# A change to a kernel

A Trainium2 kernel in raw Bass for eight cores. Each change is traced through the code before it is run; then its result is given, and at the end why.

## The inputs

From the reference program:

~~~python
D_MODEL = 1024
BATCH = 8
SEQ = 4096
DEPTH = 1
ATTN_WIDTH = D_MODEL // 2
HGRN_WIDTH = D_MODEL - ATTN_WIDTH
MIX_WIDTH = ATTN_WIDTH + HGRN_WIDTH
ATTN_HEAD_DIM = 64
ATTN_HEADS = ATTN_WIDTH // ATTN_HEAD_DIM
HGRN_EXPAND = 128
HGRN_HEADS = HGRN_WIDTH // HGRN_EXPAND
DILATED_PATTERNS = ((128, 1), (512, 4), (2048, 16))
ATTN_BLOCK = 128
ROPE_THETA = 500000.0
ROPE_DIMS = ATTN_HEAD_DIM // 4
HGRN_CHUNK = 64
NORM_EPS = 1e-6
IN_COLS = 4 * ATTN_WIDTH + 4 * HGRN_WIDTH
def setup_inputs(seed: int = 0) -> dict:
    key = jax.random.key(seed)
    ks = jax.random.split(key, 10)
    x = jax.random.normal(ks[0], (BATCH, SEQ, D_MODEL), jnp.float32)
    offset = jax.random.randint(ks[1], (BATCH, 1), 0, 4096, dtype=jnp.int32)
    positions = (offset + jnp.arange(SEQ, dtype=jnp.int32)[None, :]).astype(jnp.int32)
    w_in = jax.random.normal(ks[2], (DEPTH, D_MODEL, IN_COLS), jnp.float32) * D_MODEL ** -0.5
    w_out = jax.random.normal(ks[3], (DEPTH, MIX_WIDTH, D_MODEL), jnp.float32) * MIX_WIDTH ** -0.5
    mix_norm_w = 1.0 + 0.02 * jax.random.normal(ks[4], (DEPTH, D_MODEL), jnp.float32)
    attn_out_norm_w = 1.0 + 0.02 * jax.random.normal(ks[5], (DEPTH, ATTN_WIDTH), jnp.float32)
    hgrn_out_norm_w = 1.0 + 0.02 * jax.random.normal(ks[6], (DEPTH, HGRN_WIDTH), jnp.float32)
    hgrn_lb_raw = 0.1 * jax.random.normal(ks[7], (DEPTH + 1, HGRN_WIDTH), jnp.float32)
    final_norm_w = 1.0 + 0.02 * jax.random.normal(ks[8], (D_MODEL,), jnp.float32)
    return {"x": x, "positions": positions, "w_in": w_in, "w_out": w_out,
            "mix_norm_w": mix_norm_w, "attn_out_norm_w": attn_out_norm_w,
            "hgrn_out_norm_w": hgrn_out_norm_w, "hgrn_lb_raw": hgrn_lb_raw,
            "final_norm_w": final_norm_w}
~~~

## The kernel

This version passes the check below. Parts that the changes do not touch are left out, as marked.

~~~python
import contextlib
import numpy as np
import concourse.bass as bass
import concourse.mybir as mybir
from concourse.bass_utils import run_bass_kernel_spmd
F32 = mybir.dt.float32
BF16 = mybir.dt.bfloat16
I32 = mybir.dt.int32
AF = mybir.ActivationFunctionType
ALU = mybir.AluOpType
D = 1024
EPS = 1e-6
# ... lines 13 to 22 left out
C_AW = 8
# ... lines 24 to 34 left out
def _const_table():
    c = np.zeros((128, NCST), np.float32)
    p = np.arange(128)
    half = 8
# ... lines 39 to 52 left out
def build(S=4096):
# ... lines 54 to 56 left out
    x_d = nc.dram_tensor("x", [S, D], F32, kind="ExternalInput").ap()
    pos_d = nc.dram_tensor("pos", [128, S // 16], I32, kind="ExternalInput").ap()
    win_d = nc.dram_tensor("w_in", [D, 4096], F32, kind="ExternalInput").ap()
    wout_d = nc.dram_tensor("w_out", [D, D], F32, kind="ExternalInput").ap()
# ... lines 61 to 64 left out
    v_d = nc.dram_tensor("v_scr", [S, 768], BF16, kind="Internal").ap()
    sg_d = nc.dram_tensor("sg_scr", [4, 128, S], BF16, kind="Internal").ap()
    yh_d = nc.dram_tensor("yh_scr", [4, 128, S], BF16, kind="Internal").ap()
    cs_t = nc.dram_tensor("cs_scr", [2, 8, S], F32, kind="Internal")
    cs_d = cs_t.ap()
    x_v = x_d.rearrange("(n j p) d -> n p j d", j=4, p=128)
    out_v = out_d.rearrange("(n j p) d -> n p j d", j=4, p=128)
    win_v = win_d.rearrange("(dc p) c -> p dc c", p=128)
    wout_v = wout_d.rearrange("(mc p) c -> mc p c", p=128)
    yh_v = yh_d.rearrange("h p t -> p h t")
    rot_v = qk_d.rearrange("b (h e) t -> (b h) e t", h=2)
    c1, c2, c3 = _split_2pi()
    H4 = range(4)
    stack = contextlib.ExitStack()
    with stack:
        def sem(name):
            return stack.enter_context(nc.semaphore(name))
        def pool_of(st_):
            def sb(name, shape, dt):
                return st_.enter_context(nc.sbuf_tensor(name, list(shape), dt))
# ... lines 85 to 87 left out
        sb, _ = pool_of(stack)
        CST = sb("CST", [128, 32], F32)
# ... lines 90 to 92 left out
        sb, ps = pool_of(ph)
        KINDS = ("F", "Q", "V", "aq", "ak", "av", "G", "ag")
        WCOL = {"F": 2560, "Q": 2048, "V": 3072, "G": 3584, "aq": 0, "ak": 512, "av": 1024, "ag": 1536}
        W = {k: sb("W_" + k, [128, 8, 512], BF16) for k in KINDS}
# ... lines 97 to 132 left out
        Y1 = [sb(f"Y1_{h}", [128, 512], F32) for h in H4]
# ... lines 134 to 152 left out
        tpi = Y1[0].bitcast(I32)[:, 0:256]
        cosc, sinc = LNR[0][:, 0:256], LNR[1][:, 0:256]
        ph.close()
# ... lines 156 to 180 stand in the diff
        Rrb = sb("Rrb", [128, 512], F32)
        Y1b = sb("Y1b", [128, 512], F32)
        sgl = [sb(f"sgl{i}", [128, 512], BF16) for i in range(2)]
        yT = sb("yT", [128, 4, S], BF16)
        WO = sb("WO", [128, 8, 1024], BF16)
        wso = sb("wso", [128, 1024], F32)
        fnw = sb("fnw_sb", [128, D], F32)
        yhl = [sb(f"yhl{i}", [128, 4, 512], BF16) for i in range(2)]
# ... lines 189 to 193 left out
        pO = [ps(f"pO{i}", [128, 2, 512], F32) for i in range(2)]
        bs.close()
        NZ = 6
        cs = contextlib.ExitStack()
        sb, ps = pool_of(cs)
        zt = [sb(f"zt{i}", [128, 1024], F32) for i in range(NZ)]
# ... lines 200 to 220 left out
        s_xt = [sem(f"xt{j}") for j in H4]
# ... lines 222 to 251 left out
        s_sum = sem("sum")
# ... lines 253 to 267 left out
        s_RO = sem("RO")
        s_roo = sem("roo")
        s_AM = sem("AM")
# ... lines 271 to 278 stand in the diff
        s_mskD = sem("mskD")
        s_mskP = sem("mskP")
        s_pv = sem("pv")
        s_ev = sem("ev")
        s_sgl = [sem(f"sgl{i}") for i in range(2)]
        s_SQY = sem("SQY")
        s_pU = sem("pU")
        s_LNRb = sem("LNRb")
        s_Rrb = sem("Rrb")
        s_Y1b = sem("Y1b")
        s_yT = sem("yT")
        s_wso = sem("wso")
        s_WO = sem("WO")
        s_fnw = sem("fnw")
        s_yhl = [sem(f"yhl{i}") for i in range(2)]
        s_zt = [sem(f"zt{i}") for i in range(NZ)]
        s_pc = sem("pc")
# ... lines 296 to 300 left out
        s_out = [sem(f"out{i}") for i in range(NZ)]
# ... lines 302 to 306 left out
        for h in H4:
            SLOT["F", h] = 2 * h
            SLOT["Q", h] = 2 * h + 1
        for n, k in enumerate(("V", "aq", "ak", "av", "G", "ag")):
            for u in H4:
# ... lines 312 to 316 left out
        PIECES = [(k, m) for k in KINDS for m in H4]
# ... lines 318 to 322 left out
        def sp_p(e):
            e.dma_start(out=CST[:], in_=cst_d[:, 0:32]).then_inc(s_cst, 16)
# ... lines 325 to 417 left out
        def pe_p(e):
# ... lines 419 to 422 left out
            def proj(st, k, u, evicted):
# ... lines 424 to 432 left out
                for dc in range(8):
                    if k in ("V", "av"):
                        ins = e.matmul(out=pp[b][:], lhsT=act[:, dc, u * 128:(u + 1) * 128], rhs=W[k][:, dc, :], start=(dc == 0), stop=(dc == 7))
                    else:
                        ins = e.matmul(out=pp[b][:], lhsT=W[k][:, dc, u * 128:(u + 1) * 128], rhs=act[:, dc, :], start=(dc == 0), stop=(dc == 7))
                ins.then_inc(s_pj, 1)
            def x_tr(st, j):
# ... lines 440 to 443 left out
                for dc in range(8):
                    ins = e.transpose(out=ptr[:, dc * 128:(dc + 1) * 128], in_=hn[n % 2][:, dc * 128:(dc + 1) * 128], identity=identb[:])
# ... lines 446 to 454 left out
            def intra(st, h):
# ... lines 456 to 462 left out
                for a in range(0, 512, 128):
                    m, b = a + 64, a + 128
                    ins = e.matmul(out=pa[:, m:b], lhsT=kinv[i % 2][:, a:b], rhs=qdec[:, h, m:b], start=True, stop=True)
                ins.then_inc(s_pa, 1)
            def state_in(st, h):
# ... lines 468 to 472 left out
                for c in H4:
                    ins = e.matmul(out=pkv[:, c, :], lhsT=kT[i % 2][:, c, :], rhs=Vt[:, c, h * 128:(h + 1) * 128], start=True, stop=True)
                ins.then_inc(s_pkv, 1)
            def outputs(st, h):
# ... lines 477 to 482 left out
                for j in H4:
                    js = slice(j * 128, (j + 1) * 128)
                    e.matmul(out=po[b][:, js], lhsT=Vt[:, j, h * 128:(h + 1) * 128], rhs=attm[b][:, j, :], start=(j == 0), stop=False)
                    ins = e.matmul(out=po[b][:, js], lhsT=stB[b][:, j, :], rhs=qdec[:, h, js], start=False, stop=(j == 3))
# ... lines 487 to 554 left out
        def act_p(e):
# ... lines 556 to 592 left out
            def weights(n):
                k, m = PIECES[n]
                e.wait_ge(s_wst[n % NW], 16 * (n // NW + 1))
                e.activation(out=W[k][:, 2 * m + 1, :], in_=wst[n % NW][:, 1, :], func=AF.Copy, scale=CST[:, C_G + 2 * m + 1:C_G + 2 * m + 2]).then_inc(s_WA, 1)
            def state_b(st, h):
# ... lines 598 to 601 left out
                for c in H4:
                    if c:
                        e.wait_ge(s_U, 4 * i + c)
                    src = stC[:, h, :] if c == 0 else stS[i % 2][:, c - 1, :]
                    e.activation(out=stB[i % 2][:, c, :], in_=src, func=AF.Copy, scale=gt[:, h, c:c + 1]).then_inc(s_stB, 1)
# ... lines 607 to 618 left out
            def values_a(st, j):
# ... lines 620 to 625 left out
                dst = bass.AP(vst[n % 2], 0, [[768, 128], [192, 4], [128, 2], [1, 64]])
                e.activation(out=dst, in_=t.rearrange("p (c h e) -> p c h e", c=4, h=2), func=AF.Copy).then_inc(s_vst, 1)
            def first_keys_queries():
                for b in range(2):
                    e.wait_ge(s_qo[b], 16 * NST)
                    e.wait_ge(s_ko[b], 16 * NST)
                    e.wait_ge(s_vo[b], 16 * NST)
# ... lines 633 to 644 stand in the diff
                    e.wait_ge(s_E1, i - 2)
                    e.wait_ge(s_Mt, 2 * (i - 2))
                e.wait_ge(s_TH, i + 1)
                e.activation(out=CUM[i % 3][:], in_=TH[:, h, :], func=AF.Ln, scale=lbA[:, h:h + 1], bias=lbB[:, h:h + 1]).then_inc(s_LF, 1)
            def decays(st, h):
# ... lines 650 to 653 left out
                e.activation(out=E2[i % 2][:], in_=CUM[i % 3][:], func=AF.Exp, scale=-1.0, bias=lnA[:, h:h + 1]).then_inc(s_E2, 1)
# ... lines 655 to 668 left out
            def square(st, h):
# ... lines 670 to 673 left out
                e.activation(out=SQ[:], in_=po[i % 2][:], func=AF.Square).then_inc(s_SQ, 1)
            def norm(st, h):
# ... lines 676 to 681 left out
                e.activation(out=LNR[i % 2][:], in_=pa[:], func=AF.Ln, scale=1.0 / 128, bias=eps_ap).then_inc(s_LNR, 1)
                e.wait_ge(s_LNR, i + 1)
                e.activation(out=LNR[i % 2][:], in_=LNR[i % 2][:], func=AF.Exp, scale=-0.5).then_inc(s_Rr, 1)
            e.wait_ge(s_tmp4, 1)
            e.activation(out=tmp4b[:], in_=tmp4[:], func=AF.Tanh, scale=0.5).then_inc(s_tmp4b, 1)
# ... lines 687 to 771 left out
        def dve_p(e):
# ... lines 773 to 814 left out
            def values(st, j):
                n = 4 * st + j
                e.wait_ge(s_pj, gidx(st, "V", j) + 1)
                if st:
                    e.wait_ge(s_po, 4 * st)
                e.tensor_copy(out=Vt[:, j, :], in_=bank_of(st, "V", j)[:]).then_inc(s_Vt, 1)
# ... lines 821 to 858 left out
            def states(st, h):
# ... lines 860 to 864 left out
                for c in H4:
                    src = stC[:, h, :] if c == 0 else stS[i % 2][:, c - 1, :]
                    dst = stC[:, h, :] if c == 3 else stS[i % 2][:, c, :]
# ... lines 868 to 876 left out
            def scale(st, h):
# ... lines 878 to 957 left out
        def pool_p(e):
# ... lines 959 to 962 left out
            def state_b(st, h):
# ... lines 964 to 967 left out
                for c in H4:
                    src = stC[:, h, :] if c == 0 else stS[i % 2][:, c - 1, :]
# ... lines 970 to 981 left out
            def gated(st, h):
# ... lines 983 to 987 left out
                e.tensor_tensor(out=yh[i % 2][:], in0=Y1[h][:], in1=SG[:, h, :], op=ALU.mult).then_inc(s_yh, 1)
            def rotate(st):
# ... lines 990 to 995 left out
                e.tensor_tensor(out=ra, in0=RT1[:], in1=COS, op=ALU.mult).then_inc(s_rab, 1)
                e.tensor_tensor(out=rb, in0=RT2[:], in1=SIN, op=ALU.mult).then_inc(s_rab, 1)
# ... lines 998 to 1000 left out
                e.tensor_tensor(out=ra, in0=RT2[:], in1=COS, op=ALU.mult).then_inc(s_rab, 1)
                e.tensor_tensor(out=rb, in0=RT1[:], in1=SIN, op=ALU.mult).then_inc(s_rab, 1)
                e.wait_ge(s_rab, n + 4)
                e.tensor_tensor(out=RO2[:], in0=ra, in1=rb, op=ALU.add).then_inc(s_RO, 1)
            for n, (t, val) in enumerate(((stC, 0.0), (attm[0], 0.0), (attm[1], 0.0), (vst[0], 1.0), (vst[1], 1.0))):
# ... lines 1006 to 1010 left out
            for st in range(NST):
# ... lines 1012 to 1021 left out
                else:
                    for h in H4:
# ... lines 1024 to 1030 left out
                for h in H4:
                    gated(st, h)
            e.wait_ge(s_yh, 4 * NST)
# ... lines 1034 to 1054 stand in the diff
            return slice(s0, s0 + d * 127 + 1, d)
        def queries(b, d, r, j, nb):
            s0 = r + d * 128 * j - b * HB
            return slice(s0, s0 + d * (128 * nb - 1) + 1, d)
        def score_blocks(g):
# ... lines 1060 to 1144 stand in the diff
            if units[g][1] == "a":
                n_d += 1
                msk_of[g] = (s_mskD, n_d)
# ... lines 1148 to 1154 stand in the diff
            seen[prob(g).name] = g
        ADD_LAG, SQ_LAG, SUM_LAG, Y_LAG = LAG + 1, LAG + 2, LAG + 3, LAG + 5
        NSTEP = NU + Y_LAG + 1
# ... lines 1158 to 1164 stand in the diff
        def pair(step):
            return [g for g in (step, step + 1) if g < NU]
        def pair_sums_at(step, lag):
            return sums_at(step, lag) + sums_at(step + 1, lag)
        for step in range(0, NSTEP, 2):
            for g in pair(step):
# ... lines 1171 to 1173 left out
            for n in pair_sums_at(step, SUM_LAG):
# ... lines 1175 to 1177 left out
        def load_kq(e, s):
            b, c = divmod(s, 4)
# ... lines 1180 to 1199 stand in the diff
            stage_wait(e, 1, "sp")
            def gates(n):
                s, st = divmod(n, 4)
                b, c = divmod(s, 4)
                t0 = b * HB + st * 512
# ... lines 1205 to 1236 stand in the diff
            e.wait_ge(s_U, 16 * NST)
            e.wait_ge(s_Y1, 4 * NST)
            def scores(g):
                s = units[g][0]
# ... lines 1241 to 1245 left out
                for ks, qs, col, w in score_blocks(g):
                    for hh in range(2):
                        hp = slice(hh * 64, (hh + 1) * 64)
                        ins = e.matmul(out=t[:, hh, col:col + w], lhsT=kTb[s % 2][hp, ks], rhs=qTb[s % 2][hp, qs], start=True, stop=True)
# ... lines 1250 to 1268 stand in the diff
            def norm_sums(n):
                rg = ring_of_sum[n]
                e.wait_ge(*ring_free[rg - 2])
                e.wait_ge(s_SQY, 2 * n + 2)
                t = psc[rg % 2][:, 0, :]
                e.matmul(out=t[0:64], lhsT=onesb[:, 0:64], rhs=SQX[:], start=True, stop=True)
                e.matmul(out=t[64:128], lhsT=onesb[:, 0:64], rhs=SQY[:], start=True, stop=True).then_inc(s_pU, 1)
            for step in range(0, NSTEP, 2):
                for g in pair(step):
                    scores(g)
                for g in (step - LAG, step - LAG + 1):
                    if 0 <= g < NU and has_values(g):
                        values(g)
                for n in pair_sums_at(step, SUM_LAG):
# ... lines 1283 to 1285 left out
        def act_b(e):
            def unit(g):
                e.wait_ge(s_sc, g + 1)
                if prob_prev[g] is not None:
# ... lines 1290 to 1304 stand in the diff
                    e.wait_ge(s_Rrb, n)
                e.activation(out=LNRb[:], in_=psc[ring_of_sum[n] % 2][:, 0, :], func=AF.Ln, scale=1.0 / 64).then_inc(s_LNRb, 1)
                e.wait_ge(s_LNRb, n + 1)
                if n:
                    e.wait_ge(s_Y1b, 2 * n)
                e.activation(out=Rrb[:], in_=LNRb[:], func=AF.Exp, scale=-0.5).then_inc(s_Rrb, 1)
            for step in range(0, NSTEP, 2):
                for g in pair(step):
                    unit(g)
                for n in pair_sums_at(step, SQ_LAG):
                    squares(n)
                for n in pair_sums_at(step, SUM_LAG):
# ... lines 1317 to 1319 left out
        def dve_b(e):
            e.wait_ge(s_pj, gidx(NST - 1, "av", 3) + 1)
            e.wait_ge(s_AM, 16)
            for hh in range(2):
                for r in H4:
                    e.tensor_copy(out=mska[0][:, hh, r, :], in_=AM[:, 128:256])
                    ins = e.tensor_copy(out=mska[1][:, hh, r, :], in_=AM[:, (r % 2) * 128:(r % 2) * 128 + 128])
            ins.then_inc(s_mska, 1)
            e.wait_ge(s_mska, 1)
            def mask(g):
                s, kind, n, k = units[g]
                t = prob(g)[:].rearrange("p h q -> p (h q)")
                e.wait_ge(s_exp, g + 1)
# ... lines 1333 to 1352 stand in the diff
                if n:
                    e.wait_ge(s_yT, n)
                else:
# ... lines 1356 to 1362 stand in the diff
                t0 = b * HB + st * 512
                e.wait_ge(s_Y1b, 2 * n + 2)
                e.wait_ge(s_sgl[n % 2], 16 * (n // 2 + 1))
                e.tensor_tensor(out=yT[:, c, t0:t0 + 512], in0=Y1b[:], in1=sgl[n % 2][:], op=ALU.mult).then_inc(s_yT, 1)
            def out_weights(m):
                e.wait_ge(s_wso, 16 * (m + 1))
                e.tensor_copy(out=WO[:, m, :], in_=wso[:]).then_inc(s_WO, 1)
            for step in range(NSTEP):
                if step < NU and units[step][1] == "a":
                    mask(step)
                g = step - ADD_LAG
                if g in closes:
                    evict(g)
                for n in sums_at(step, Y_LAG):
# ... lines 1377 to 1383 stand in the diff
        def pool_b(e):
            e.wait_ge(s_pj, gidx(NST - 1, "av", 3) + 1)
            se = float(np.sqrt(EPS))
            for n, (half, col, val) in enumerate(((0, 0, 1.0), (64, 0, se), (0, 1, se), (64, 1, 1.0))):
                if n:
                    e.wait_ge(s_scx, n)
                e.memset(ap=scx[half:half + 64, col:col + 1], constant=val).then_inc(s_scx, 1)
            def mask(g):
# ... lines 1392 to 1406 stand in the diff
                        ins = e.affine_select(out=after, in_=after, pattern=[[0, 2], [0, nafter], [-1, 128]], compare_op=ALU.is_ge, fill=0.0, base=0, channel_multiplier=1)
                ins.then_inc(s_mskP, 1)
            e.wait_ge(s_scx, 4)
            for step in range(NU):
                if units[step][1] != "a":
                    mask(step)
# ... lines 1413 to 1440 stand in the diff
            stage_wait(e, 2, "pe")
            e.wait_ge(s_WO, 8)
            for n in range(NT):
                st, j = divmod(n, 4)
                e.wait_ge(s_yhl[st % 2], 16 * (st // 2 + 1))
                for dh in range(2):
# ... lines 1447 to 1449 left out
                    cols = slice(dh * 512, (dh + 1) * 512)
                    for c in H4:
                        e.matmul(out=pc[i % 8][:], lhsT=yT[:, c, n * 128:(n + 1) * 128], rhs=WO[:, c, cols], start=(c == 0), stop=False)
                    for h in H4:
                        ins = e.matmul(out=pc[i % 8][:], lhsT=yhl[st % 2][:, h, j * 128:(j + 1) * 128], rhs=WO[:, 4 + h, cols], start=False, stop=(h == 3))
                    ins.then_inc(s_pc, 1)
        def act_c(e):
            stage_wait(e, 2, "act")
            for n in range(NT):
# ... lines 1459 to 1464 left out
                e.activation(out=junkc[:], in_=zt[n % NZ][:], func=AF.Square, accum_out=ssc[:, k:k + 1]).then_inc(s_ssc, 1)
# ... lines 1466 to 1468 left out
                e.activation(out=lnrc[:, k:k + 1], in_=ssc[:, k:k + 1], func=AF.Ln, scale=1.0 / D, bias=eps_ap).then_inc(s_lnrc, 1)
# ... lines 1470 to 1472 left out
                e.activation(out=rstdc[:, k:k + 1], in_=lnrc[:, k:k + 1], func=AF.Exp, scale=-0.5).then_inc(s_rstdc, 1)
        def dve_c(e):
            stage_wait(e, 2, "dve")
            e.wait_ge(s_fnw, 16)
            def normed(n):
                z = zt[n % NZ]
                e.wait_ge(s_rstdc, n + 1)
                e.wait_ge(s_zadd, 2 * n + 2)
                e.scalar_tensor_tensor(out=z[:], in0=z[:], scalar=rstdc[:, n % 2:n % 2 + 1], in1=fnw[:], op0=ALU.mult, op1=ALU.mult).then_inc(s_zn, 1)
            for n in range(NT):
                z = zt[n % NZ]
                e.wait_ge(s_zt[n % NZ], 16 * (n // NZ + 1))
                for dh in range(2):
                    i = 2 * n + dh
                    cols = slice(dh * 512, (dh + 1) * 512)
                    e.wait_ge(s_pc, i + 1)
# ... lines 1489 to 1492 left out
        with nc.Block() as block:
            @block.tensor
            def _(e):
# ... lines 1496 to 1499 left out
            def _(e):
# ... lines 1501 to 1504 left out
            def _(e):
# ... lines 1506 to 1509 left out
            def _(e):
# ... lines 1511 to 1513 left out
            def _(e):
# ... lines 1515 to 1518 left out
def prep_core_inputs(inputs, b, S=4096):
# ... lines 1520 to 1536 left out
def kernel(x, positions, w_in, w_out, mix_norm_w, attn_out_norm_w, hgrn_out_norm_w, hgrn_lb_raw, final_norm_w):
# ... lines 1538 to 1540 left out
    B, S, _ = np.asarray(x).shape
    if S not in _NC_CACHE:
# ... lines 1543 to 1545 left out
    res = run_bass_kernel_spmd(nc, in_maps, core_ids=list(range(B)))
    return np.stack([np.asarray(r["out"], np.float32) for r in res.results], axis=0)
~~~

## The check

Each version is built for the chip and then run in the instruction-level simulator with its race detector on. The run must end, and the outputs must be finite and agree with the reference within bounds. A version can fail by a data race, a semaphore race, a deadlock, NaN or inf, wrong values, a read of memory that it has not written, or a refusal by the build. The simulator fills memory that was never written with NaN and refuses most reads of bytes that still belong to an earlier tile.

## Change 1, to the kernel above

~~~diff
--- before.py
+++ after.py
@@ -156,25 +156,23 @@
         LAG = 4
         bs = contextlib.ExitStack()
         sb, ps = pool_of(bs)
-        kTb, qTb, V4, V1 = [None] * 2, [None] * 2, [None] * 2, [None] * 2
-        def stretch_tiles(i):
+        kTb, qTb = [None] * 2, [None] * 2
+        def keys_queries(i):
             kTb[i] = sb(f"kTb{i}", [128, S], BF16)
             qTb[i] = sb(f"qTb{i}", [128, S // 2], BF16)
-            V4[i] = sb(f"V4_{i}", [128, 4, 5, 192], BF16)
-            V1[i] = sb(f"V1_{i}", [128, 17, 192], BF16)
-        stretch_tiles(0)
-        V16 = sb("V16", [128, 16, 2, 192], BF16)
+        keys_queries(0)
+        V16 = sb("V16", [128, 4, 4, 2, 192], BF16)
+        V4 = sb("V4", [128, 4, 5, 192], BF16)
+        V1 = [sb(f"V1_{i}", [128, 9, 192], BF16) for i in range(2)]
         AM = sb("AM", [128, 256], F32)
         mska = [sb(f"mska{b}", [128, 2, 4, 128], BF16) for b in range(2)]
         scx = sb("scx", [128, 2], F32)
-        Pa = [sb(f"Pa{i}", [128, 2, 512], BF16) for i in range(5)]
-        Pp4 = sb("Pp4", [128, 2, 512], BF16)
+        Pc = [sb(f"Pc{i}", [128, 2, 512], BF16) for i in range(7)]
+        P1 = [sb(f"P1_{i}", [128, 2, 512], BF16) for i in range(6)]
         Pp1 = sb("Pp1", [128, 2, 128], BF16)
-        P4 = [sb(f"P4_{i}", [128, 2, 512], BF16) for i in range(6)]
-        P1 = [sb(f"P1_{i}", [128, 2, 512], BF16) for i in range(6)]
-        accF = [sb(f"accF{i}", [128, 2, 512], F32) for i in range(2)]
-        acc = sb("acc16", [128, 2, S // 2], F32)
-        stretch_tiles(1)
+        acc = [sb(f"acc{i}", [128, 2, S // 2], F32) for i in range(2)]
+        accF = [sb(f"accF{i}", [128, 2, 512], F32) for i in range(3)]
+        keys_queries(1)
         SQX = sb("SQX", [128, 512], BF16)
         SQY = sb("SQY", [128, 512], BF16)
         LNRb = sb("LNRb", [128, 512], F32)
@@ -271,8 +269,8 @@
         s_mska = sem("mska")
         s_scx = sem("scx")
         s_kq = [sem(f"kq{i}") for i in range(2)]
-        s_V16 = sem("V16")
-        s_V4 = [sem(f"V4_{i}") for i in range(2)]
+        s_V16 = [sem(f"V16_{r}") for r in range(4)]
+        s_V4 = [sem(f"V4_{r}") for r in range(4)]
         s_V1 = [sem(f"V1_{i}") for i in range(2)]
         s_sc = sem("sc")
         s_exp = sem("exp")
@@ -633,12 +631,15 @@
                 e.wait_ge(s_roo, 16 * NST)
                 e.wait_ge(s_pj, gidx(NST - 1, "V", 3) + 1)
                 load_kq(e, 0)
-                load_v4(e, 0)
+                for r in H4:
+                    load_v16(e, 0, r)
             def first_values():
                 e.wait_ge(s_pj, gidx(NST - 1, "ak", 3) + 1)
                 e.dma_start(out=AM[:], in_=cst_d[:, C_AMASK:C_AMASK + 256]).then_inc(s_AM, 16)
-                load_v16(e, 0)
-                load_v1(e, 0)
+                for r in H4:
+                    load_v4(e, 0, r)
+                load_v1(e, 0, 0)
+                load_v1(e, 0, 1)
             def log_f(st, h):
                 i = 4 * st + h
                 if i >= 3:
@@ -1034,21 +1035,26 @@
             e.nop().then_inc(s_end["pool"], 1)
         HB = S // 2
         units = []
-        for s in range(8):
-            b, c = divmod(s, 4)
-            for n in range(4 if b == 0 else 8):
-                units.append((s, "a", n, 0))
-            if b:
-                units.append((s, "p4", 4, 0))
-                units.append((s, "p1", 4, 0))
-            for st in range(4 * b, 4 * b + 4):
-                for kind in ("d4", "d1"):
-                    for k in range(2):
-                        units.append((s, kind, st, k))
+        last_of = {}
+        for s in range(9):
+            for r in H4:
+                if s < 8:
+                    if s < 4:
+                        units += [(s, "a", r, 0), (s, "d4", r, 0), (s, "d4", r, 1)]
+                    else:
+                        units += [(s, "a", r, 0), (s, "d4", r, 0), (s, "a", r, 1), (s, "d4", r, 1)]
+                    last_of[s, "C", r] = len(units) - 1
+                if s and r < 2:
+                    units += [(s - 1, "d1", 2 + r, 0), (s - 1, "d1", 2 + r, 1)]
+                    last_of[s - 1, "D", 2 + r] = len(units) - 1
+            if s < 8:
+                if s >= 4:
+                    units.append((s, "p1", 0, 0))
+                for st in range(2):
+                    units += [(s, "d1", st, 0), (s, "d1", st, 1)]
+                    last_of[s, "D", st] = len(units) - 1
         NU = len(units)
         at = {u: g for g, u in enumerate(units)}
-        last_of = {u[0]: g for g, u in enumerate(units)}
-        last_a = {u[0]: g for g, u in enumerate(units) if u[1] == "a"}
         NSUM = 32
         def keys(d, r, j):
             s0 = r + d * 128 * j
@@ -1060,85 +1066,89 @@
             s, kind, n, k = units[g]
             b = s // 4
             if kind == "a" and b == 0:
-                return [(keys(16, 4 * n + i, 0), queries(0, 16, 4 * n + i, 0, 1), i * 128, 128) for i in H4]
+                return [(keys(16, n + 4 * i, 0), queries(0, 16, n + 4 * i, 0, 1), i * 128, 128) for i in H4]
             if kind == "a":
-                return [(keys(16, 2 * n + i, kb), queries(1, 16, 2 * n + i, 1, 1), (2 * i + kb) * 128, 128) for i in range(2) for kb in range(2)]
-            if kind == "p4":
-                return [(keys(4, r, 3), queries(1, 4, r, 4, 1), r * 128, 128) for r in H4]
+                return [(keys(16, n + 4 * (2 * k + i), kb), queries(1, 16, n + 4 * (2 * k + i), 1, 1), (2 * i + kb) * 128, 128) for i in range(2) for kb in range(2)]
             if kind == "p1":
                 return [(keys(1, 0, 15), queries(1, 1, 0, 16, 1), 0, 128)]
+            if kind == "d4" and b == 0:
+                return [(keys(4, n, j), queries(0, 4, n, j, 2 if j < 3 else 1), (j % 2) * 256, 256 if j < 3 else 128) for j in (2 * k, 2 * k + 1)]
+            if kind == "d4" and k == 0:
+                return [(keys(4, n, 4), queries(1, 4, n, 4, 2), 0, 256), (keys(4, n, 7), queries(1, 4, n, 7, 1), 256, 128), (keys(4, n, 3), queries(1, 4, n, 4, 1), 384, 128)]
             if kind == "d4":
-                nb = 2 if n % 4 < 3 else 1
-                return [(keys(4, 2 * k + i, n), queries(b, 4, 2 * k + i, n, nb), i * 256, nb * 128) for i in range(2)]
+                return [(keys(4, n, j), queries(1, 4, n, j, 2), (j - 5) * 256, 256) for j in (5, 6)]
             res = []
             for i in range(2):
-                j = 4 * n + 2 * k + i
+                j = 16 * b + 4 * n + 2 * k + i
                 nb = 2 if j % 16 < 15 else 1
                 res.append((keys(1, 0, j), queries(b, 1, 0, j, nb), i * 256, nb * 128))
             return res
         def cols_of(t, g):
-            bl = score_blocks(g)
-            if bl[0][3] == 128 and len(bl) == 2:
-                return t.rearrange("p h (k q) -> p h k q", k=2)[:, :, :, 0:128]
-            return t[:, :, 0:bl[-1][2] + bl[-1][3]]
+            return t[:, :, 0:max(col + w for _, _, col, w in score_blocks(g))]
+        ring_index = {}
+        for u in units:
+            if u[1] in ("a", "d4"):
+                ring_index[u] = sum(v[1] in ("a", "d4") for v in ring_index)
+            elif u[1] == "d1":
+                ring_index[u] = sum(v[1] == "d1" for v in ring_index)
         def prob(g):
-            s, kind, n, k = units[g]
-            if kind == "a":
-                return Pa[(4 * s + n if s < 4 else 8 * s - 16 + n) % 5]
-            if kind == "p4":
-                return Pp4
+            kind = units[g][1]
             if kind == "p1":
                 return Pp1
-            return (P4 if kind == "d4" else P1)[((4 * s + n % 4) % 3) * 2 + k]
+            return P1[ring_index[units[g]] % 6] if kind == "d1" else Pc[ring_index[units[g]] % 7]
         def pieces(g):
             s, kind, n, k = units[g]
             b = s // 4
             res = []
             if kind == "a" and b == 0:
                 for i in H4:
-                    res.append((g, i * 128, 128, slice(i * 128, (i + 1) * 128), 16, (4 * n + i, 0)))
+                    res.append((g, i * 128, 128, slice(i, 512, 4), V16[:, n, i, 0]))
             elif kind == "a":
                 for i in range(2):
-                    o = (n % 2) * 256 + i * 128
                     for kb in range(2):
-                        res.append((g, (2 * i + kb) * 128, 128, slice(o, o + 128), 16, (2 * n + i, kb)))
+                        res.append((g, (2 * i + kb) * 128, 128, slice(2 * k + i, 512, 4), V16[:, n, 2 * k + i, kb]))
+            elif kind == "d4" and b == 0:
+                for j in (2 * k, 2 * k + 1):
+                    w = 256 if j < 3 else 128
+                    res.append((g, (j % 2) * 256, w, slice(j * 128, j * 128 + w), V4[:, n, j]))
+            elif kind == "d4" and k == 0:
+                res.append((g, 0, 256, slice(0, 256), V4[:, n, 1]))
+                res.append((g, 256, 128, slice(384, 512), V4[:, n, 4]))
+                res.append((g, 384, 128, slice(0, 128), V4[:, n, 0]))
             elif kind == "d4":
-                for i in range(2):
-                    r = 2 * k + i
-                    o = slice(r, 512, 4)
-                    if n % 4:
-                        res.append((at[s, "d4", n - 1, k], i * 256 + 128, 128, o, 4, (r, n - 1 - 3 * b)))
-                    elif b:
-                        res.append((at[s, "p4", 4, 0], r * 128, 128, o, 4, (r, 0)))
-                    res.append((g, i * 256, 128, o, 4, (r, n - 3 * b)))
+                for j in range(2):
+                    res.append((g, j * 256, 256, slice(j * 256 + 128 * (1 - j), j * 256 + 128 * (1 - j) + 256), V4[:, n, 2 + j]))
             elif kind == "d1":
-                j = 4 * n + 2 * k - 15 * b
-                if k == 0 and n % 4:
-                    res.append((at[s, "d1", n - 1, 1], 384, 128, slice(0, 128), 1, (j - 1,)))
+                def block(j):
+                    return v1_block(b, n // 2, j)
+                j = 4 * n + 2 * k
+                if k == 0 and n:
+                    res.append((at[s, "d1", n - 1, 1], 384, 128, slice(0, 128), block(j - 1)))
                 elif k == 0 and b:
-                    res.append((at[s, "p1", 4, 0], 0, 128, slice(0, 128), 1, (0,)))
-                res.append((g, 0, 256, slice(k * 256, k * 256 + 256), 1, (j,)))
+                    res.append((at[s, "p1", 0, 0], 0, 128, slice(0, 128), block(-1)))
+                res.append((g, 0, 256, slice(k * 256, k * 256 + 256), block(j)))
                 if k == 0:
-                    res.append((g, 256, 256, slice(128, 384), 1, (j + 1,)))
+                    res.append((g, 256, 256, slice(128, 384), block(j + 1)))
                 else:
-                    res.append((g, 256, 128, slice(384, 512), 1, (j + 1,)))
+                    res.append((g, 256, 128, slice(384, 512), block(j + 1)))
             return res
-        def group_of(g):
+        def v1_block(b, half, j):
+            return V1[half][:, j + b if half == 0 else j - 7, :]
+        def queries_of(g):
             s, kind, n, k = units[g]
-            if kind == "a":
-                return s * 8 + (n if s < 4 else n // 2)
-            return s * 8 + 4 + n % 4
+            return (s, "D" if kind == "d1" else "C", n)
         def has_values(g):
-            return units[g][1] not in ("p4", "p1")
-        opens, closes, pv_after, last_use, msk_of = set(), set(), {}, {}, {}
+            return units[g][1] != "p1"
+        opens, closes, pv_after, last_use, msk_of, group = set(), set(), {}, {}, {}, {}
         n_pv = n_d = n_p = 0
-        seen = {}
         for g in range(NU):
             if has_values(g):
                 n_pv += 1
-                if group_of(g) not in seen:
+                if queries_of(g) not in group:
+                    group[queries_of(g)] = len(group)
                     opens.add(g)
-                seen[group_of(g)] = g
+                if g == last_of[queries_of(g)]:
+                    closes.add(g)
                 for piece in pieces(g):
                     last_use[piece[0]] = n_pv
             pv_after[g] = n_pv
@@ -1148,7 +1158,6 @@
             else:
                 n_p += 1
                 msk_of[g] = (s_mskP, n_p)
-        closes = set(seen.values())
         prob_prev, seen = {}, {}
         for g in range(NU):
             prob_prev[g] = seen.get(prob(g).name)
@@ -1158,7 +1167,7 @@
         def sums_at(step, lag):
             g = step - lag
             if 0 <= g < NU and units[g][1] == "d1" and units[g][3] == 1:
-                return [units[g][0] * 4 + units[g][2] % 4]
+                return [units[g][0] * 4 + units[g][2]]
             return []
         ring_of_unit, ring_of_sum, ring_free = {}, {}, {}
         n_ring = 0
@@ -1180,20 +1189,20 @@
             i = s % 2
             e.dma_start(out=kTb[i][:, 0:HB * (b + 1)], in_=qk_d[4 + c][:, 0:HB * (b + 1)]).then_inc(s_kq[i], 16)
             e.dma_start(out=qTb[i][:], in_=qk_d[c][:, HB * b:HB * (b + 1)]).then_inc(s_kq[i], 16)
-        def load_v16(e, s):
+        def load_v16(e, s, r):
             b, c = divmod(s, 4)
-            src = v_d.rearrange("(j p r) f -> p r j f", r=16, p=128)[:, :, :, c * 192:(c + 1) * 192]
+            src = v_d.rearrange("(j p i r) f -> p r i j f", r=4, i=4, p=128)[:, r, :, :, c * 192:(c + 1) * 192]
             for j in range(b + 1):
-                e.dma_start(out=V16[:, :, j, :], in_=src[:, :, j, :]).then_inc(s_V16, 16)
-        def load_v4(e, s):
+                e.dma_start(out=V16[:, r, :, j, :], in_=src[:, :, j, :]).then_inc(s_V16[r], 16)
+        def load_v4(e, s, r):
             b, c = divmod(s, 4)
-            src = v_d.rearrange("(j p r) f -> p r j f", r=4, p=128)[:, :, 3 * b:4 + 4 * b, c * 192:(c + 1) * 192]
-            for r in H4:
-                e.dma_start(out=V4[s % 2][:, r, 0:4 + b, :], in_=src[:, r]).then_inc(s_V4[s % 2], 16)
-        def load_v1(e, s):
+            src = v_d.rearrange("(j p r) f -> p r j f", r=4, p=128)[:, r, 3 * b:4 + 4 * b, c * 192:(c + 1) * 192]
+            e.dma_start(out=V4[:, r, 0:4 + b, :], in_=src).then_inc(s_V4[r], 16)
+        def load_v1(e, s, half):
             b, c = divmod(s, 4)
-            src = v_d.rearrange("(j p) f -> p j f", p=128)[:, 15 * b:16 + 16 * b, c * 192:(c + 1) * 192]
-            e.dma_start(out=V1[s % 2][:, 0:16 + b, :], in_=src).then_inc(s_V1[s % 2], 16)
+            j0, j1 = ((0, 8) if b == 0 else (15, 24)) if half == 0 else (16 * b + 7, 16 * b + 16)
+            src = v_d.rearrange("(j p) f -> p j f", p=128)[:, j0:j1, c * 192:(c + 1) * 192]
+            e.dma_start(out=V1[half][:, 0:j1 - j0, :], in_=src).then_inc(s_V1[half], 16)
         def v16_count(s):
             return 16 * (s + 1 if s < 4 else 4 + 2 * (s - 3))
         def sp_b(e):
@@ -1205,32 +1214,66 @@
                 if n >= 2:
                     e.wait_ge(s_yT, n - 1)
                 e.dma_start(out=sgl[n % 2][:], in_=sg_d[c][:, t0:t0 + 512]).then_inc(s_sgl[n % 2], 16)
+            def out_weights(m):
+                if m:
+                    e.wait_ge(s_WO, m)
+                e.dma_start(out=wso[:], in_=wout_v[m]).then_inc(s_wso, 16)
+            def next_values(s, r):
+                if s < 7:
+                    e.wait_ge(s_pv, pv_after[last_of[s, "C", r]])
+                    load_v16(e, s + 1, r)
+                    load_v4(e, s + 1, r)
             for b in range(3):
                 e.wait_ge(s_sgo[b], 16 * ((4 * NST + 2 - b) // 3))
             for b in range(2):
                 e.wait_ge(s_yho[b], 32 * NST)
+            load_kq(e, 1)
+            gates(0)
+            gates(1)
             for s in range(8):
-                if s < 7:
-                    if s:
-                        e.wait_ge(s_sc, last_of[s - 1] + 1)
-                        e.wait_ge(s_pv, pv_after[last_of[s - 1]])
-                    load_kq(e, s + 1)
-                    load_v4(e, s + 1)
-                    load_v1(e, s + 1)
-                gates(4 * s)
-                gates(4 * s + 1)
-                if s < 7:
-                    e.wait_ge(s_pv, pv_after[last_a[s]])
-                    load_v16(e, s + 1)
+                next_values(s, 0)
                 if s < 4:
-                    for m in (2 * s, 2 * s + 1):
-                        if m:
-                            e.wait_ge(s_WO, m)
-                        e.dma_start(out=wso[:], in_=wout_v[m]).then_inc(s_wso, 16)
+                    out_weights(2 * s)
                 if s == 4:
                     e.dma_start(out=fnw[:], in_=fnw_d).then_inc(s_fnw, 16)
-                gates(4 * s + 2)
-                gates(4 * s + 3)
+                next_values(s, 1)
+                if s:
+                    gates(4 * s - 2)
+                    gates(4 * s - 1)
+                    e.wait_ge(s_sc, last_of[s - 1, "D", 3] + 1)
+                    e.wait_ge(s_pv, pv_after[last_of[s - 1, "D", 3]])
+                    if s < 7:
+                        load_kq(e, s + 1)
+                    else:
+                        for st in range(2):
+                            load_yh(e, st)
+                        for n in range(3):
+                            load_x(e, n)
+                    load_v1(e, s, 1)
+                next_values(s, 2)
+                if s < 4:
+                    out_weights(2 * s + 1)
+                next_values(s, 3)
+                if s:
+                    gates(4 * s)
+                    gates(4 * s + 1)
+                if s < 7:
+                    e.wait_ge(s_pv, pv_after[last_of[s, "D", 1]])
+                    load_v1(e, s + 1, 0)
+                else:
+                    e.wait_ge(s_pv, pv_after[last_of[s, "C", 3]])
+                    for n in range(3, NZ):
+                        load_x(e, n)
+            gates(30)
+            gates(31)
+        def load_x(e, n):
+            if n >= NZ:
+                e.wait_ge(s_out[n % NZ], 16 * (n // NZ))
+            e.dma_start(out=zt[n % NZ][:], in_=x_v[n // 4][:, n % 4, :]).then_inc(s_zt[n % NZ], 16)
+        def load_yh(e, st):
+            if st >= 2:
+                e.wait_ge(s_pc, 8 * (st - 1))
+            e.dma_start(out=yhl[st % 2][:], in_=yh_v[:, :, st * 512:(st + 1) * 512]).then_inc(s_yhl[st % 2], 16)
         def pe_b(e):
             e.wait_ge(s_sgA, 4 * NST)
             e.wait_ge(s_LNR, 4 * NST)
@@ -1250,19 +1293,18 @@
                 ins.then_inc(s_sc, 1)
             def values(g):
                 s, kind, n, k = units[g]
-                G = group_of(g)
+                G = group[queries_of(g)]
                 if g in opens and G >= 2:
                     e.wait_ge(s_ev, G - 1)
                 if kind == "a":
-                    e.wait_ge(s_V16, v16_count(s))
+                    e.wait_ge(s_V16[n], v16_count(s))
                 elif kind == "d4":
-                    e.wait_ge(s_V4[s % 2], 64 * (s // 2 + 1))
+                    e.wait_ge(s_V4[n], 16 * (s + 1))
                 else:
-                    e.wait_ge(s_V1[s % 2], 16 * (s // 2 + 1))
+                    e.wait_ge(s_V1[n // 2], 16 * (s + 1))
                 e.wait_ge(*msk_of[g])
                 todo = pieces(g)
-                for n_, (gp, col, w, oc, dd, blk) in enumerate(todo):
-                    vb = V16[:, blk[0], blk[1], :] if dd == 16 else V4[s % 2][:, blk[0], blk[1], :] if dd == 4 else V1[s % 2][:, blk[0], :]
+                for n_, (gp, col, w, oc, vb) in enumerate(todo):
                     for hh in range(2):
                         ins = e.matmul(out=pO[G % 2][:, hh, oc], lhsT=vb[:, hh * 64:hh * 64 + 128], rhs=prob(gp)[:, hh, col:col + w], start=g in opens and n_ == 0, stop=g in closes and n_ + 1 == len(todo), skip_group_check=True)
                 ins.then_inc(s_pv, 1)
@@ -1290,15 +1332,14 @@
                     e.wait_ge(s_pv, last_use[prob_prev[g]])
                 e.activation(out=cols_of(prob(g)[:], g), in_=cols_of(psc[ring_of_unit[g] % 2][:], g), func=AF.Exp, scale=0.125).then_inc(s_exp, 1)
             def squares(n):
-                s, st = divmod(n, 4)
-                e.wait_ge(s_ev, s * 8 + 4 + st + 1)
+                e.wait_ge(s_ev, group[n // 4, "D", n % 4] + 1)
                 if n:
                     e.wait_ge(s_pU, n)
                 else:
                     e.wait_ge(s_scx, 4)
                     stage_wait(e, 1, "act")
-                e.activation(out=SQX[:], in_=accF[n % 2][:, 0, :], func=AF.Square, scale=scx[:, 0:1]).then_inc(s_SQY, 1)
-                e.activation(out=SQY[:], in_=accF[n % 2][:, 1, :], func=AF.Square, scale=scx[:, 1:2]).then_inc(s_SQY, 1)
+                e.activation(out=SQX[:], in_=accF[n % 3][:, 0, :], func=AF.Square, scale=scx[:, 0:1]).then_inc(s_SQY, 1)
+                e.activation(out=SQY[:], in_=accF[n % 3][:, 1, :], func=AF.Square, scale=scx[:, 1:2]).then_inc(s_SQY, 1)
             def rsqrt(n):
                 e.wait_ge(s_pU, n + 1)
                 if n:
@@ -1333,20 +1374,18 @@
                 e.tensor_tensor(out=t, in0=t, in1=mska[s // 4][:].rearrange("p h r q -> p (h r q)"), op=ALU.mult).then_inc(s_mskD, 1)
             def evict(g):
                 s, kind, n, k = units[g]
-                G = group_of(g)
+                G = group[queries_of(g)]
                 e.wait_ge(s_pv, pv_after[g])
-                if kind == "a":
-                    if s:
-                        e.wait_ge(s_ev, s * 8)
-                    r0 = 4 * (G % 8)
-                    dst = acc[:].rearrange("p h (i r) -> p h r i", r=16)[:, :, r0:r0 + 4, :]
-                    e.tensor_copy(out=dst, in_=pO[G % 2][:].rearrange("p h (r i) -> p h r i", r=4)).then_inc(s_ev, 1)
+                if kind == "d4":
+                    if s >= 2:
+                        e.wait_ge(s_ev, group[s - 2, "D", 3] + 1)
+                    e.tensor_copy(out=acc[s % 2][:, :, n::4], in_=pO[G % 2][:]).then_inc(s_ev, 1)
                 else:
-                    m = s * 4 + n % 4
-                    e.wait_ge(s_ev, s * 8 + 4)
-                    if m >= 2:
-                        e.wait_ge(s_Y1b, 2 * m - 2)
-                    e.tensor_tensor(out=accF[m % 2][:], in0=pO[G % 2][:], in1=acc[:, :, (n % 4) * 512:(n % 4) * 512 + 512], op=ALU.add).then_inc(s_ev, 1)
+                    m = s * 4 + n
+                    e.wait_ge(s_ev, group[s, "C", 3] + 1)
+                    if m >= 3:
+                        e.wait_ge(s_Y1b, 2 * m - 4)
+                    e.tensor_tensor(out=accF[m % 3][:], in0=pO[G % 2][:], in1=acc[s % 2][:, :, n * 512:(n + 1) * 512], op=ALU.add).then_inc(s_ev, 1)
             def scale(n):
                 c = n // 4 % 4
                 e.wait_ge(s_Rrb, n + 1)
@@ -1356,7 +1395,7 @@
                     stage_wait(e, 1, "dve")
                 for hh in range(2):
                     hp = slice(hh * 64, (hh + 1) * 64)
-                    e.scalar_tensor_tensor(out=Y1b[hp, :], in0=accF[n % 2][hp, hh, :], scalar=CST[hp, C_AW + c:C_AW + c + 1], in1=Rrb[hp, :], op0=ALU.mult, op1=ALU.mult).then_inc(s_Y1b, 1)
+                    e.scalar_tensor_tensor(out=Y1b[hp, :], in0=accF[n % 3][hp, hh, :], scalar=CST[hp, C_AW + c:C_AW + c + 1], in1=Rrb[hp, :], op0=ALU.mult, op1=ALU.mult).then_inc(s_Y1b, 1)
             def gate(n):
                 s, st = divmod(n, 4)
                 b, c = divmod(s, 4)
@@ -1377,7 +1416,7 @@
                     scale(n)
                     gate(n)
                 for m in range(8):
-                    if step == last_of[m // 2] - 6 + 6 * (m % 2):
+                    if step == (last_of[m // 2, "C", 3] if m % 2 == 0 else last_of[m // 2 + 1, "C", 0]):
                         out_weights(m)
             e.wait_ge(s_yT, NSUM)
             e.nop().then_inc(s_end["dve"], 1)
@@ -1392,15 +1431,12 @@
                 s, kind, n, k = units[g]
                 bl = score_blocks(g)
                 e.wait_ge(s_exp, g + 1)
-                if kind == "p4":
-                    t = prob(g)[:].rearrange("p h (r q) -> p (h r) q", r=4)
-                    ins = e.affine_select(out=t, in_=t, pattern=[[0, 8], [-1, 128]], compare_op=ALU.is_ge, fill=0.0, base=0, channel_multiplier=1)
-                elif kind == "p1":
+                if kind == "p1":
                     t = prob(g)[:]
                     ins = e.affine_select(out=t, in_=t, pattern=[[0, 2], [-1, 128]], compare_op=ALU.is_ge, fill=0.0, base=0, channel_multiplier=1)
                 else:
                     t = prob(g)[:].rearrange("p h (k s q) -> p h k s q", k=2, s=2)
-                    nafter = sum(x[3] == 256 for x in bl)
+                    nafter = 1 if cols_of(prob(g)[:], g).shape[2] < 512 else 2
                     same, after = t[:, :, :, 0, :], t[:, :, 0:nafter, 1, :]
                     ins = e.affine_select(out=same, in_=same, pattern=[[0, 2], [0, 2], [1, 128]], compare_op=ALU.is_ge, fill=0.0, base=0, channel_multiplier=-1)
                     if nafter:
@@ -1413,28 +1449,14 @@
             e.wait_ge(s_mskP, n_p)
             e.nop().then_inc(s_end["pool"], 1)
         def sp_c(e):
-            def load_x(n):
-                if n >= NZ:
-                    e.wait_ge(s_out[n % NZ], 16 * (n // NZ))
-                e.dma_start(out=zt[n % NZ][:], in_=x_v[n // 4][:, n % 4, :]).then_inc(s_zt[n % NZ], 16)
-            def load_yh(st):
-                if st >= 2:
-                    e.wait_ge(s_pc, 8 * (st - 1))
-                e.dma_start(out=yhl[st % 2][:], in_=yh_v[:, :, st * 512:(st + 1) * 512]).then_inc(s_yhl[st % 2], 16)
-            e.wait_ge(s_sc, last_of[6] + 1)
-            e.wait_ge(s_pv, pv_after[last_of[6]])
-            load_yh(0)
-            load_yh(1)
-            for n in range(NZ):
-                load_x(n)
             for n in range(NT):
                 e.wait_ge(s_zn, n + 1)
                 e.dma_start(out=out_v[n // 4][:, n % 4, :], in_=zt[n % NZ][:]).then_inc(s_out[n % NZ], 16)
                 if n % 4 == 3 and n // 4 + 2 < NST:
-                    load_yh(n // 4 + 2)
+                    load_yh(e, n // 4 + 2)
                 m = n + NZ - 2
                 if NZ <= m < NT:
-                    load_x(m)
+                    load_x(e, m)
             for k in range(NZ):
                 e.wait_ge(s_out[k], 16 * ((NT - 1 - k) // NZ + 1))
         def pe_c(e):
~~~

### Trace

1. Hunks in order.
- Tiles: one V16 [128,4,4,2,192], one V4, two V1 halves, rings Pc (7) and P1 (6), two acc, three accF; Pa, Pp4 and P4 go.
- Semaphores: s_V16 and s_V4 become four each.
- ACT early loads: load_kq and V16 first, then AM, V4, V1.
- Units: order per residue r, groups (s,"C",r) and (s,"D",n); the second half of D runs inside stretch s+1.
- score_blocks, cols_of, prob, pieces, group numbering.
- Loaders and sp_b: finer waits; load_x and load_yh moved in from sp_c.
- pe_b, act_b, dve_b, pool_b: new counts, accF mod 3, acc[s%2], out_weights steps, no p4 mask.

2. Early loads against the projection weights, from the base that ph.close() frees. The W tiles are 8192 B each in KINDS order. kTb0 is 0..8192, qTb0 ends at 12288, V16 at 24576: exactly the end of W_V. The load follows `gidx(NST - 1, "V", 3) + 1`. V4 ends at 32256, V1 at 35712 and 39168, AM at 40192, below W_ak's end at 40960, and follows the "ak" wait. mska and scx fall in W_av, and their writers wait for "av". V16 for s=0 takes only j=0, tokens under 2048, the half that first_keys_queries' waits cover. Closed.

3. Later tiles written before a stage wait. Pc ends near 58656, inside W; PE has issued every projection before any score, and MATMULs complete in order. P1 ends near 70944, Pp1 near 71456, acc0 near 87840, acc1 near 104224, accF near 116512. Does accF hit a phase A tile still in use? D0's units are 12 and 13, so its eviction is at DVE step 18. At step 11, `last_of[0,"C",3]`, DVE runs out_weights(0) and waits for s_wso; SP sends that only after its stage wait and the s_sgo and s_yho waits. accF is ordered. acc0 is written from step 7, but its values needed s_mskP, which Pool raises after its phase A. Which old tiles lie beneath is in the lines left out; the passing layout wrote much of this range early too.

4. Space: before SQX the old sum is about 132384 B, the new one about 128800 B. No growth.

5. Do the query columns agree? A C group holds local queries n+4m. Residue 16 value n+4i gives m = i+4q, hence `slice(i, 512, 4)`. V16 splits t = 2048j+16p+4i+r, so V16[:,n,i] holds that residue. d4, b=1, k=0: key 4 is V4 index 1 (cols 0..256), key 7 index 4 (384..512), key 3 index 0 (0..128); k=1: keys 5 and 6 at indices 2 and 3, columns 128 and 256. Eviction to `acc[s % 2][:, :, n::4]` has 512 columns. All agree.

6. Masks. For d4 b=1 k=0 the width is 512, so nafter is 2: slot (1,1) is key 3 against query 4, the "after" form that p4 had. For b=0 k=1 and the last d1 unit the width is 384 and nafter is 1. For k=1 of b=1 both blocks are 256 wide. Correct.

7. V1 halves. b=0: j 0..7 and 7..15; b=1: 15..23 and 23..31. v1_block(1,0,-1) is index 0; v1_block(b,1,7) is index 0 of the second half, the block that n=2 needs for its carried tile. At most nine blocks each. Closed.

8. PSUM groups. Each C group's three or four units are contiguous, as are each D group's two, so numbering by first appearance alternates pO. The first piece starts the bank; the Trainium skill's PSUM page says this clears the bits of the whole bank, so later pieces overwrite clear columns and add elsewhere. The a-units between them cover all 512 columns.

9. exp of d1 index i waits for last use of i-6, which is at the latest values of i-5, at least five units back. PE issues values(g-4) no later than the step after scores(g) with only psc between, so no cycle. Pc reuse is seven units or more back.

10. accF: m waits `2 * m - 4`, which is 2(m-3)+2, so scale(m-3) is done. Is it issued earlier on DVE? Scale is at lag 9, eviction at lag 5, so the ends must lie over 4 apart. The tightest place is the tail, s=7, where D groups follow each other two units apart: three groups are six units. Rsqrt(n) needs scale(n-1), at DVE step g+7; its evict(g+2) has values issued by PE step g+6. It moves.

11. acc[s%2] for s>=2 waits for (s-2,"D",3), evicted in stretch s-1. The D add waits for C3 of its s. Closed.

12. SP order. For s>=4, gates(4s-2) follows next_values(s,1): C1 ends at base+9, its values come by PE step base+13, and gate D2 is first wanted at DVE step base+14. Do those values need that gate? Their masks and the eviction of group G-2 are earlier, so no. For s<4 the wanted step is base+13 against base+11. out_weights(2s+1) waits for DVE step last_of[s,"C",3], which needs only gates already sent. out_weights(7) is sent at s=3 and used at last_of[4,"C",0]. gates(30) and (31) come after pv of C3, needing yT 29 and 30. No cycle.

13. Loads. V16[r] counts 16(s+1), then 4+2(s-3) times 16; V4 and V1 count 16(s+1), with each reload after the values that waited for the full previous count. load_kq(s+1) follows the scores of (s-1,"D",3).

14. Moved zt loads. zt0..2 cover 0..12288, which is kTb0 and qTb0, free after the last scores of s=6. zt3..5 cover exactly V16, and wait for `last_of[7, "C", 3]`. yhl is its own tile, and s_yho was met earlier.

15. Forecast: no fault is found. The riskiest new access is the early write of accF and acc over phase A tiles; DVE's s_wso wait at step 11 closes accF, and Pool's s_mskP orders acc after Pool's work. The unseen tile map and the five extra semaphores leave some doubt.

Verdict before the run: it passes the check (chance of passing: 77 in 100).

### Result

The version passed the check. It also gave the right result on a Trainium2 chip.

## Why change 1 passed

A near version deadlocked:

~~~text
DeadlockException: Deadlock detected!
simulate(): machine quiescent with 5 timeline(s) still parked — deadlock:
  Core 0: DVE waits for an instruction of its own.
  Core 0: DVE is stuck at I-12243 (EventSemaphore, just before kernel.py:1388): Y1b (Sem211) is 56 and must be >= 58. DVE I-12247 (TensorScalarPtr, kernel.py:1398) would add 1, but comes 4 instructions after this wait, on the same engine; 7 more instructions would add to it.
[cut]
~~~

From that version to this one:

~~~diff
--- before.py
+++ after.py
@@ -172,5 +172,5 @@
         Pp1 = sb("Pp1", [128, 2, 128], BF16)
         acc = [sb(f"acc{i}", [128, 2, S // 2], F32) for i in range(2)]
-        accF = [sb(f"accF{i}", [128, 2, 512], F32) for i in range(2)]
+        accF = [sb(f"accF{i}", [128, 2, 512], F32) for i in range(3)]
         keys_queries(1)
         SQX = sb("SQX", [128, 512], BF16)
@@ -1339,6 +1339,6 @@
                     e.wait_ge(s_scx, 4)
                     stage_wait(e, 1, "act")
-                e.activation(out=SQX[:], in_=accF[n % 2][:, 0, :], func=AF.Square, scale=scx[:, 0:1]).then_inc(s_SQY, 1)
-                e.activation(out=SQY[:], in_=accF[n % 2][:, 1, :], func=AF.Square, scale=scx[:, 1:2]).then_inc(s_SQY, 1)
+                e.activation(out=SQX[:], in_=accF[n % 3][:, 0, :], func=AF.Square, scale=scx[:, 0:1]).then_inc(s_SQY, 1)
+                e.activation(out=SQY[:], in_=accF[n % 3][:, 1, :], func=AF.Square, scale=scx[:, 1:2]).then_inc(s_SQY, 1)
             def rsqrt(n):
                 e.wait_ge(s_pU, n + 1)
@@ -1384,7 +1384,7 @@
                     m = s * 4 + n
                     e.wait_ge(s_ev, group[s, "C", 3] + 1)
-                    if m >= 2:
-                        e.wait_ge(s_Y1b, 2 * m - 2)
-                    e.tensor_tensor(out=accF[m % 2][:], in0=pO[G % 2][:], in1=acc[s % 2][:, :, n * 512:(n + 1) * 512], op=ALU.add).then_inc(s_ev, 1)
+                    if m >= 3:
+                        e.wait_ge(s_Y1b, 2 * m - 4)
+                    e.tensor_tensor(out=accF[m % 3][:], in0=pO[G % 2][:], in1=acc[s % 2][:, :, n * 512:(n + 1) * 512], op=ALU.add).then_inc(s_ev, 1)
             def scale(n):
                 c = n // 4 % 4
@@ -1396,5 +1396,5 @@
                 for hh in range(2):
                     hp = slice(hh * 64, (hh + 1) * 64)
-                    e.scalar_tensor_tensor(out=Y1b[hp, :], in0=accF[n % 2][hp, hh, :], scalar=CST[hp, C_AW + c:C_AW + c + 1], in1=Rrb[hp, :], op0=ALU.mult, op1=ALU.mult).then_inc(s_Y1b, 1)
+                    e.scalar_tensor_tensor(out=Y1b[hp, :], in0=accF[n % 3][hp, hh, :], scalar=CST[hp, C_AW + c:C_AW + c + 1], in1=Rrb[hp, :], op0=ALU.mult, op1=ALU.mult).then_inc(s_Y1b, 1)
             def gate(n):
                 s, st = divmod(n, 4)
~~~

The weakest place is the end of the unit list. For `s == 8` only `(7, "d1", 2, ...)` and `(7, "d1", 3, ...)` are emitted, directly behind `(7, "d1", 0, ...)` and `(7, "d1", 1, ...)`. Sums 28 to 31 therefore close at X, X+2, X+4 and X+6. DVE evicts at `ADD_LAG` 5 and scales at `Y_LAG` 9. Within one step `evict(g)` precedes `scale(n)`.

With two `accF`, sum 30 reuses the tile of sum 28. `evict` at X+9 waits for `2 * m - 2` = 58, which `scale(28)` supplies at X+9, later on the same queue. This matches the near run: Y1b is 56, needs 58, and the instruction that adds comes four later on DVE.

With three, sum 31 waits for `2 * m - 4` = 58 at X+11, after `scale(28)` at X+9. Sum 30 needs only 56, given by `scale(27)`. The deciding rule comes from the code: the reuse distance in units must exceed `Y_LAG - ADD_LAG` = 4. Three groups give six, two give four.

Earlier stretches place a C group of three or four units between D1 and D2, and between D2 and D3. In the former kernel each sum took four units, `d4` and `d1` twice, so two tiles gave eight.

The trace in hindsight. The forecast was right. Step 10 decided it: "three groups are six units", over the 4 that must be exceeded; the near version's two tiles give four units, which only equals it.

Step 2 is false in "mska and scx fall in W_av". By its own layout `mska[0]` begins at 40192, inside `W_ak`, which ends at 40960; the rest and `scx` lie in `W_av`. The "av" wait covers both, so the closing holds.

Steps 3 and 15 rested on the left-out tile map and phase A code; the trace took only Pool's order from `s_mskP`. The pass settles the doubts about early writes and semaphore count for the checker. The correct chip output agrees but does not prove the absence of a race.

To carry over. When units are regrouped so that sums close closer together, recount at the list's tail, for every rotating buffer, whether the reuse distance exceeds the lag between its writer and its last reader on the same queue, including their order within one step.
